# A change to a kernel

A Trainium2 kernel in raw Bass. Each change is traced through the code before it is run; then its result is given, and at the end why.

## The inputs

From the reference program:

~~~python
D_MODEL = 1024
BATCH = 1
SEQ = 2048
DEPTH = 1
POOL_WINDOWS = (2, 4, 8, 16)
POOL_GROUP = D_MODEL // 16
D_A = POOL_GROUP * len(POOL_WINDOWS)
N_HEADS = 8
HEAD_DIM = 64
D_B = N_HEADS * HEAD_DIM
Q_BLOCK = 128
SSM_GROUP = 16
D_C = D_MODEL // 4
SSM_GROUPS = D_C // SSM_GROUP
SSM_STATE = 64
DT_MIN = 0.001
DT_MAX = 0.1
DEEPNORM_ALPHA = (2.0 * DEPTH) ** 0.25
DEEPNORM_BETA = (8.0 * DEPTH) ** -0.25
LN_EPS = 1e-5
N_BRANCHES = 3
IN_SIZES = (D_A, D_A,
            D_B, D_B, D_B,
            N_HEADS,
            D_B,
            D_C, D_C,
            N_BRANCHES * D_MODEL)
IN_SPLITS = tuple(int(v) for v in np.cumsum(IN_SIZES)[:-1])
D_IN = int(sum(IN_SIZES))
F_OFFSET = D_A * 2 + D_B * 3
kernel_name = "hybrid_pool_fox_s5_gated_deepnorm"
~~~

The reference program's inputs, by name, type and shape:

~~~text
x: float32 [1, 2048, 1024]
w_in: float32 [1, 1024, 6152]
b_in: float32 [1, 6152]
pool_w: float32 [1, 4, 64, 64]
pool_scale: float32 [1, 256]
ssm_a_re: float32 [1, 16, 64]
ssm_a_im: float32 [1, 16, 64]
ssm_log_dt: float32 [1, 16]
ssm_b_re: float32 [1, 16, 64, 16]
ssm_b_im: float32 [1, 16, 64, 16]
ssm_c_re: float32 [1, 16, 16, 64]
ssm_c_im: float32 [1, 16, 16, 64]
ssm_d: float32 [1, 256]
w_glu: float32 [1, 256, 256]
b_glu: float32 [1, 256]
w_up_a: float32 [1, 256, 1024]
w_up_b: float32 [1, 512, 1024]
w_up_c: float32 [1, 256, 1024]
w_out: float32 [1, 1024, 1024]
ln_g: float32 [1, 1024]
ln_b: float32 [1, 1024]
~~~

## The kernel

This version passes the check below. Parts that the changes do not touch are left out, as marked.

~~~python
from contextlib import ExitStack
import numpy as np
import concourse.bass as bass
from concourse import mybir
F32 = mybir.dt.float32
F32R = mybir.dt.float32r
BF16 = mybir.dt.bfloat16
ACT = mybir.ActivationFunctionType
ALU = mybir.AluOpType
AX_X = mybir.AxisListType.X
P = 128
D = 1024
S = 2048
KT = D // P
HALF = S // 2
BANK = 512
NCH = HALF // BANK
WINDOWS = (2, 4, 8, 16)
HEADS = 8
HD = 64
D_B = HEADS * HD
D_C = D // 4
GROUPS, GC = 16, 16
TAU = 8
CHUNKS = HALF // TAU
ALPHA = 2.0 ** 0.25
EPS = 1e-5
T_ZC, T_ZA, T_SIL, T_QKV, T_GATE = 2, 2, 8, 12, 24
T_SIL0 = T_ZC + T_ZA
T_QKV0 = T_SIL0 + T_SIL
T_HALF = T_QKV0 + T_QKV
F_LOW = 32
TWO_PI = 6.283185307179586
# ... lines 34 to 46 stand in the diff
        def sem(name):
            return ctx.enter_context(nc.semaphore(name))
        wf_raw = sb("wf_raw", [P, KT, HEADS])
# ... lines 50 to 64 stand in the diff
        zs_y = zs_flat.rearrange("p (t c) -> p t c", t=TAU)
        glu_v = zs_flat.rearrange("p (e t) -> p e t", e=2)
# ... lines 67 to 73 stand in the diff
        kern = xw[0:GC, :, 0:P]
        fcum = m_in[0:HEADS].rearrange("p g c -> p (g c)")
        bx, by, cx, cy, bb, bw = (sb(n, [P, GROUPS, GC]) for n in ("bx", "by", "cx", "cy", "bb", "bw"))
        dT = sb("dT", [GC, GROUPS])
# ... lines 78 to 92 left out
        z_stored = [sem(f"z_stored{i}") for i in range(2)]
# ... lines 94 to 104 left out
        uses, at = {}, 0
        for hf in range(2):
            first = (("pool", 4), ("in_table", 4), ("kern", 4), ("v", 4))
# ... lines 108 to 244 left out
        def _(dve):
# ... lines 246 to 330 left out
            def state_inputs(hf):
# ... lines 332 to 335 left out
                for i in range(4):
                    ps = bank("v", hf, i)
                    src = ps[:].rearrange("p (g c) -> p g c", g=4)
# ... lines 339 to 629 left out
        def _(pool):
# ... lines 631 to 725 left out
            for hf in range(2):
# ... lines 727 to 741 left out
                for j in reversed(range(6)):
                    d = 1 << j
                    n = CHUNKS // (2 * d) - 1
                    combine(hf, j, slice(3 * d, 3 * d + 2 * d * (n - 1) + 1, 2 * d),
                            slice(2 * d, 2 * d + 2 * d * (n - 1) + 1, 2 * d), n)
# ... lines 747 to 754 stand in the diff
            pool.wait_ge(pool_stored, 64)
            pool.wait_ge(glu_stored, 64)
            pool.wait_ge(f_stored, 16)
def fill_plan():
# ... lines 759 to 770 left out
    ends, splits, done = {s: [] for s in slots}, {s: [] for s in slots}, 0
    splits["start"].append(1)
    for n, s in enumerate(slots):
        before, done = done, done + counts[s]
# ... lines 775 to 781 left out
Q_TILES = S // P
PHASE_HEADS = HEADS // 2
G_TILES = T_GATE // PHASE_HEADS
FILL_SHORT = (9, 6)
# ... lines 786 to 792 stand in the diff
            return ctx.enter_context(nc.sbuf_tensor(name, shape, dt))
        def sem(name):
            return ctx.enter_context(nc.semaphore(name))
# ... lines 796 to 807 stand in the diff
        row_sum = sb("row_sum", [P, Q_TILES])
# ... lines 809 to 817 left out
        gw_loaded = [sem(f"gw_loaded{i}") for i in range(2)]
        passed = [sem(f"passed{i}") for i in range(3)]
        g_stored = [sem(f"g_stored{i}") for i in range(NCH)]
# ... lines 821 to 840 stand in the diff
            w_rows = io["w_tiles"].rearrange("m p (k c) -> (m p) k c", c=P)
            def load_w(first_row, par):
                sp.dma_start(gw_raw[par][:], w_rows[bass.ds(first_row, P)]).then_inc(gw_loaded[par], 16)
            def store(row, now, m2, c):
                sp.wait_ge(g_ready, m2 + (NCH + 1))
# ... lines 846 to 852 left out
            for phase in range(2):
                now = (1 - phase) * HALF
                m0 = phase * T_GATE
                with sp.Fori(0, T_GATE // 2 - 1) as i:
                    for u in range(2):
                        for c in range(NCH):
                            store(i * (2 * P) + u * P, now, i * 4 + (m0 * 2 + 2 * u + c), c)
                        sp.wait_ge(g_done, i * 4 + (m0 * 2 + 2 * u + 2))
# ... lines 861 to 867 stand in the diff
                        if phase == 0 and u == 1:
                            sp.wait_ge(x_lo_used, NCH * T_GATE - NCH + c + 1)
                            for k in range(0, KT, 2):
                                rows = io["xT"][k * P:(k + 2) * P].rearrange("(k p) t -> p k t", p=P)
# ... lines 872 to 878 stand in the diff
                sp.wait_ge(g_stored[c], 16 * (2 * T_GATE + 1))
            sp.wait_ge(early_loaded, 16 * EARLY)
        @block.gpsimd
        def _(pool):
            def load_kq(q_row):
                for half in (slice(0, HD), slice(HD, P)):
                    pool.dma_start(k_ll[half].bitcast(F32), scr["qkvT"][bass.ds(q_row + D_B, HD)]).then_inc(kq_loaded, 16)
                    pool.dma_start(q_st[half].bitcast(F32), scr["qkvT"][bass.ds(q_row, HD)]).then_inc(kq_loaded, 16)
            def load_v(q_row):
                pool.dma_start(vT[:], scr["qkvT"][bass.ds(q_row + 2 * D_B, HD)]).then_inc(v_loaded, 16)
            def load_f(h):
                pool.dma_start(f_row[:], scr["fcum"][bass.ds(h, 1)].partition_broadcast(P)).then_inc(f_loaded, 16)
            def store_y(h8, row, p):
                pool.wait_ge(y_ready, h8 + (p + 1))
                pool.dma_start(scr["mixT"][bass.ds(row, HD), p * 2 * P:(p + 1) * 2 * P],
                               y_out[p % 2][:]).then_inc(y_stored, 16)
# ... lines 895 to 903 stand in the diff
                pool.wait_ge(s_full, h * S_PIECES + S_PIECES)
                load_kq(h * HD + HD)
                store_y(h * 8, h * HD + 2 * P, 6)
                load_v(h * HD + HD)
                pool.wait_ge(s_free, h * S_PIECES + S_PIECES)
# ... lines 909 to 923 stand in the diff
                act.wait_ge(gw_loaded[j % 2], at(G_TILES * 8, 16 * (j // 2 + 1)))
                act.activation(gw_hi[j % 2][:], gw_raw[j % 2][:], ACT.Copy).then_inc(gw_split_hi, 1)
            def gates(at, in_phase, slot):
                for j in w_splits[slot]:
                    split_w(at, j)
                for piece in fill_ends[slot]:
                    j, c = divmod(piece, NCH)
                    act.wait_ge(g_done, at(G_TILES * NCH, piece + 1))
                    act.wait_ge(g_stored[c], at(G_TILES * 16, 16 * (j + 1)))
                    act.sem_inc(passed[0])
                    act.activation(g_out[c][:], g_ps[c][:], ACT.Tanh, scale=0.5,
                                   bias=g_bias[:, bass.ds(in_phase(G_TILES, j), 1)]).then_inc(g_ready, 1)
            def low_rows(at, p):
                act.wait_ge(o_full, at(8, p + 1))
                act.activation(o_low[:], o_ps[HD:P, 0, :], ACT.Copy).then_inc(o_low_ready, 1)
            def split_kq(loaded):
                act.wait_ge(kq_loaded, loaded)
                act.activation(k_hh[:], k_ll[:].bitcast(F32), ACT.Copy).then_inc(k_hi, 1)
                act.activation(q_tmp[HD:P], q_st[HD:P].bitcast(F32), ACT.Copy, scale=HD ** -0.5).then_inc(q_hi_tmp, 1)
# ... lines 943 to 953 stand in the diff
                        for k in range(KT):
# ... lines 955 to 961 stand in the diff
                                   ACT.Copy).then_inc(t_hi, 1)
                gates(at, in_phase, "start")
                for t in range(Q_TILES):
                    act.wait_ge(max_ready, at(Q_TILES, t + 1))
                    row = s_sb[t % 2][:, 0:(t + 1) * P]
                    act.activation(row, row, ACT.Exp, bias=neg_max[t % 2][:],
                                   accum_out=row_sum[:, t:t + 1]).then_inc(p_ready, 1)
                    gates(at, in_phase, (t, 0))
                    if t % 2 == 0 and t >= 2:
                        low_rows(at, t // 2 - 1)
                    for j, (n, k0, keys) in enumerate(pieces(t)):
                        if j:
                            gates(at, in_phase, (t, j))
                        act.wait_ge(t_full, at(PT_USES, n + 3))
                        act.activation(pt_hi[:, k0 // P:(k0 + keys) // P, (t % 2) * P:(t % 2 + 1) * P],
# ... lines 977 to 983 stand in the diff
        @block.vector
        def _(dve):
            def split_w(at, j):
                dve.wait_ge(gw_split_hi, at(G_TILES, j + 1))
                dve.tensor_tensor(gw_lo[j % 2][:], gw_raw[j % 2][:], gw_hi[j % 2][:].bitcast(F32),
                                  ALU.subtract).then_inc(gw_split, 1)
# ... lines 990 to 1008 left out
            def split_kq(n):
                dve.wait_ge(k_hi, n)
                dve.tensor_tensor(k_ll[:], k_ll[:].bitcast(F32), k_hh[:].bitcast(F32),
                                  ALU.subtract).then_inc(k_lo, 1)
                dve.wait_ge(q_hi_tmp, n)
                dve.scalar_tensor_tensor(q_st[HD:P], q_st[HD:P].bitcast(F32), HD ** -0.5, q_tmp[HD:P].bitcast(F32),
                                         ALU.mult, ALU.subtract).then_inc(q_lo, 1)
            def before(phase):
# ... lines 1017 to 1019 left out
                else:
                    for c in range(NCH):
                        for k in range(KT):
                            cols = slice(c * BANK, (c + 1) * BANK)
# ... lines 1024 to 1030 stand in the diff
                    dve.tensor_tensor(v8[:, :, HD:], t_ps[b][:].rearrange("p (t d) -> p t d", t=8),
                                      v8[:, :, 0:HD].bitcast(F32), ALU.subtract).then_inc(t_lo, 1)
                for j in w_splits["start"]:
                    split_w(at, j)
                dve.wait_ge(f_loaded, at(16, 16))
                logits(at, 0)
                for t in range(Q_TILES):
                    if t + 1 < Q_TILES:
                        logits(at, t + 1)
                    for j in w_splits[t, 0]:
                        split_w(at, j)
                    if t % 2 == 0 and t >= 2:
                        output(at, t // 2 - 1)
                    if t % 2 == 1:
                        dve.wait_ge(p_ready, at(Q_TILES, t + 1))
                        dve.reciprocal(row_inv[:, t - 1:t + 1], row_sum[:, t - 1:t + 1]).then_inc(inv_ready, 1)
                    for n, k0, keys in pieces(t):
                        dve.wait_ge(t_hi, at(PT_USES, n + 3))
                        part = (slice(None), slice(k0 // P, (k0 + keys) // P), slice((t % 2) * P, (t % 2 + 1) * P))
                        dve.tensor_tensor(pt_lo[part], t_ps[n % 2][:, 0:keys].rearrange("p (k q) -> p k q", q=P),
# ... lines 1051 to 1057 stand in the diff
            phases(dve, before, body)
        @block.tensor
        def _(pe):
            def queries(at, t, part=slice(None)):
                for n, k0, keys in pieces(t)[part]:
                    if n >= 3:
                        pe.wait_ge(s_free, at(S_PIECES, n - 2))
# ... lines 1065 to 1082 left out
            def values(at, p):
# ... lines 1084 to 1093 left out
                pe.sem_inc(passed[2])
                for a in range(2):
# ... lines 1096 to 1106 stand in the diff
                            piece, r = divmod(filled[0], 3 * KT)
                            j, c = divmod(piece, NCH)
                            k, (w, x) = ((r, (gw_hi, x_lo)) if r < KT else
# ... lines 1110 to 1146 left out
                            values(at, t // 2 - 1)
                        turn(at, t, fill)
# ... lines 1149 to 1178 stand in the diff
        ln_g, ln_b = sb("ln_g", [P, D]), sb("ln_b", [P, D])
        stats = [sb(f"stats{m}", [P, 2, 6]) for m in range(2)]
# ... lines 1181 to 1183 left out
        u_ps = [ctx.enter_context(nc.psum_tensor(f"u_ps{i}", [P, 4, BLOCK], F32)) for i in range(2)]
        h_ps = [ctx.enter_context(nc.psum_tensor(f"h_ps{m}", [P, D], F32)) for m in range(2)]
# ... lines 1186 to 1198 stand in the diff
            body(0, True, False)
# ... lines 1200 to 1208 stand in the diff
            def load_mix(b):
                for g in range(YG):
                    for dst, src in ((mix[g], scr["mixT"]), (sil[g], scr["silT"])):
                        rows = src[g * (D // YG):(g + 1) * (D // YG)].rearrange("(k p) t -> p k t", p=P)
                        sp.dma_start(dst[:], rows[:, :, bass.ds(b * BLOCK, BLOCK)]).then_inc(mix_loaded[g], 16)
            gates = scr["gateT"].rearrange("(g d p) t -> d p g t", g=3, p=P)
            def load_gate(b, d):
                sp.dma_start(gate[d % RING][:], gates[d][:, :, bass.ds(b * BLOCK, BLOCK)]
                             ).then_inc(gate_loaded[d % RING], 16)
# ... lines 1218 to 1227 stand in the diff
                load_wu(i)
            def body(b, first, last):
                if not first and not last:
                    sp.wait_ge(y_split, b * YG + YG)
                    load_mix(b + 1)
                for d in range(KT):
                    sp.wait_ge(m_split, b * KT + (d + 1))
                    if d + RING < KT:
                        load_gate(b, d + RING)
                    elif not last:
                        load_gate(b + 1, d + RING - KT)
                    if first and d < KT // 2:
                        for k in range(2 * d, 2 * d + 2):
                            sp.dma_start(wo_raw[:, k, :], io["w_out"][:, k, :]).then_inc(wo_loaded[k // 2], 16)
                if first:
                    load_mix(1)
            blocks(sp, body)
        @block.scalar
        def _(act):
# ... lines 1247 to 1257 stand in the diff
            def root(b, m):
                act.wait_ge(h_var, b * 2 + (m + 1))
                act.activation(rstd[m][:], mean_var[m][:, 1:2], ACT.Sqrt).then_inc(h_root, 1)
            def body(b, first, last):
                for d in range(KT):
                    if first:
                        if d + EARLY < KT:
                            split_wu(d + EARLY)
                    elif d == 3:
                        root(b - 1, 1)
                    act.wait_ge(merged, b * KT + (d + 1))
                    act.activation(m_hi[:, d], gate[d % RING][:, 0], ACT.Copy, scale=0.5).then_inc(m_high, 1)
                    if first and d >= KT // 2:
# ... lines 1271 to 1297 stand in the diff
                                         ALU.subtract).then_inc(m_split, 1)
# ... lines 1299 to 1328 left out
            def body(b, first, last):
                if not first:
                    residual(b - 1, 1)
                for d in range(KT):
                    dve.wait_ge(lifted, b * KT + (d + 1))
                    dve.wait_ge(gate_loaded[d % RING], b * 32 + 16 * (d // RING + 1))
# ... lines 1335 to 1340 stand in the diff
                        normalise(b - 1, 1).then_inc(h_norm, 1)
                    g = gate[d % RING]
                    dve.wait_ge(weighted, b * KT + (d + 1))
                    dve.tensor_tensor(g[:, 0], g[:, 0], g[:, 1], ALU.add).then_inc(part_sum, 1)
                    if d:
                        split_m(b, d - 1)
                    dve.wait_ge(part_sum, b * KT + (d + 1))
# ... lines 1348 to 1362 stand in the diff
            done = BLOCKS * 8
            normalise(BLOCKS - 1, 1).then_inc(h_rstd, 1)
            dve.wait_ge(ln_loaded, 32)
# ... lines 1366 to 1370 left out
        def _(pe):
            def body(b, first, last):
                for d in range(KT):
                    if first:
                        pe.wait_ge(wu_split, d + 1)
                    if not first or d >= 2:
                        pe.wait_ge(weighted, b * KT + (d - 1))
                    for n, (k0, k1) in enumerate(BRANCH_K):
# ... lines 1379 to 1385 stand in the diff
                    mm.then_inc(lifted, 1)
                if not first:
                    pe.wait_ge(h_sum, b * 2)
                for m in range(2):
                    tok = slice(m * P, (m + 1) * P)
                    for k in range(KT):
# ... lines 1392 to 1398 stand in the diff
                                               w[:, k, c * BANK:(c + 1) * BANK], start=(k == 0 and j == 0),
# ... lines 1400 to 1403 left out
        def _(pool):
            def load_x(b, m):
                pool.dma_start(x_t[m][:], io["x_tok"][bass.ds(b * BLOCK + m * P, P)]).then_inc(xt_loaded[m], 16)
            def finish(b, m, last):
                pool.wait_ge(h_norm, b * 2 + (m + 1))
                if not (last and m == 1):
                    pool.tensor_tensor(x_t[m][:], x_t[m][:], ln_g[:], ALU.mult).then_inc(h_scaled, 1)
                    pool.wait_ge(h_scaled, b * 2 + (m + 1))
                    pool.tensor_tensor(x_t[m][:], x_t[m][:], ln_b[:], ALU.add).then_inc(h_out, 1)
                    pool.wait_ge(h_out, b * 2 + (m + 1))
                pool.dma_start(out[bass.ds(b * BLOCK + m * P, P)], x_t[m][:]).then_inc(out_stored[m], 16)
                pool.wait_ge(out_stored[m], b * 16 + 16)
                if not last:
                    load_x(b + 1, m)
# ... lines 1418 to 1431 stand in the diff
            pool.dma_start(ln_b[:], io["ln_b"].partition_broadcast(P)).then_inc(ln_loaded, 16)
            pool.wait_ge(ln_loaded, 32)
            blocks(pool, body)
def prelude(nc, ident, ident_b, mask):
    with nc.semaphore("made") as made, nc.Block() as block:
# ... lines 1437 to 1447 left out
SCRATCH = {"zcT": (D_C, S), "mixT": (D, S), "silT": (D, S), "qkvT": (3 * D_B, S), "gateT": (3 * D, S), "fcum": (HEADS, S)}
def hybrid_trunk(nc, io, out, stages=3):
    scr = {n: nc.dram_tensor(n, shape, F32, kind="Internal").ap() for n, shape in SCRATCH.items()}
    with ExitStack() as ctx:
        ident = ctx.enter_context(nc.sbuf_tensor("ident", [P, P], F32))
        mask = ctx.enter_context(nc.sbuf_tensor("mask", [P, P], BF16))
        ident_b = ctx.enter_context(nc.sbuf_tensor("ident_b", [P, P], BF16))
# ... lines 1455 to 1471 stand in the diff
    (za, ga, q, k, v, zf, gb, zc, gc, zg) = np.split(np.arange(cuts[-1]), cuts[:-1])
# ... lines 1473 to 1497 left out
def kernel(**inputs):
# ... lines 1499 to 1502 left out
    io = {n: nc.dram_tensor(f"in_{n}", a.shape, F32, kind="ExternalInput").ap() for n, a in arrays.items()}
# ... lines 1504 to 1507 left out
~~~

## The check

Each version is built for the chip and then run in the instruction-level simulator with its race detector on. The run must end, and the outputs must be finite and agree with the reference within bounds. A version can fail by a data race, a semaphore race, a deadlock, NaN or inf, wrong values, a read of memory that it has not written, or a refusal by the build. The simulator fills memory that was never written with NaN and refuses most reads of bytes that still belong to an earlier tile.

## Change 1, to the kernel above

~~~diff
--- before.py
+++ after.py
@@ -34,13 +34,45 @@
 PI_A = 6.28125
 PI_B = 0.0019350051879882812
 PI_C = TWO_PI - PI_A - PI_B
-EARLY = 3
+EARLY, EARLY_SPLIT = 3, 2
+BLOCK, YG = 2 * P, 4
+KEPT_BYTES = 4 * 2 * (16 + S // 2)
 ROUND = 1.5 * 2.0 ** 23
 def low_with_raw(nc, ctx, name, shape):
     low = ctx.enter_context(nc.sbuf_tensor(name, shape, F32R))
     raw = nc.alloc_sbuf_tensor_at(name + "_raw", shape, F32, offset=nc.sbuf_base - 4 * int(np.prod(shape[1:])))
     return low, raw
-def stage_project(nc, io, scr, ident, x_hi, x_lo, x_raw, w_hi, w_lo, w_raw):
+class Kept:
+    def __init__(self, nc, ctx, early_at):
+        homes = [nc.sbuf_base + i * KEPT_BYTES for i in range(4)]
+        ctx.enter_context(nc.sbuf_tensor("kept", [P, 4, KEPT_BYTES // 4], F32))
+        def at(name, home, shape, dt=F32, skip=0):
+            return nc.alloc_sbuf_tensor_at(name, shape, dt, offset=homes[home] + skip)
+        def sem(name):
+            return ctx.enter_context(nc.semaphore(name))
+        self.scratch = at("scratch", 0, [P, 2, HALF])
+        self.tmp = at("tmp", 1, [P, 2, 16 + HALF])
+        self.pool_u = [at(f"pool_u{i}", 2, [P, 16 + HALF], skip=i * 4 * (16 + HALF)) for i in range(2)]
+        self.xw = at("xw", 3, [P, GROUPS, CHUNKS + 1])
+        self.k_ll = at("k_ll", 0, [P, S], F32R)
+        self.q_st = at("q_st", 1, [P, S], F32R)
+        self.f_row = at("f_row", 2, [P, S])
+        self.vT = at("vT", 3, [HD, S])
+        self.q_tmp = at("q_tmp", 3, [P, S], F32R)
+        self.mix = [at(f"mix{g}", 0, [P, KT // YG, BLOCK], skip=g * 8 * P * (KT // YG)) for g in range(YG)]
+        self.sil = [at(f"sil{g}", 1, [P, KT // YG, BLOCK], skip=g * 8 * P * (KT // YG)) for g in range(YG)]
+        self.y_hi = at("y_hi", 2, [P, KT, BLOCK], F32R)
+        self.y_lo = at("y_lo", 3, [P, KT, BLOCK], F32R)
+        self.wu_at = early_at - 4 * KT * KT * P
+        self.wu_hi = nc.alloc_sbuf_tensor_at("wu_hi", [P, KT, KT, P], F32R, offset=self.wu_at)
+        self.early_raw = nc.alloc_sbuf_tensor_at("early_raw", [P, EARLY, KT, P], F32, offset=early_at)
+        self.early_lo = [nc.alloc_sbuf_tensor_at(f"wu_lo{i}", [P, KT, P], F32R, offset=early_at + i * KT * P * 4)
+                         for i in range(EARLY)]
+        self.kq_loaded, self.v_loaded, self.row_loaded = sem("kq_loaded"), sem("v_loaded"), sem("row_loaded")
+        self.mix_loaded = [sem(f"mix_loaded{g}") for g in range(YG)]
+        self.prod, self.y_high, self.y_split = sem("prod"), sem("y_high"), sem("y_split")
+        self.wu_high, self.wu_split = sem("wu_high"), sem("wu_split")
+def stage_project(nc, io, scr, kept, ident, x_hi, x_lo, x_raw, w_hi, w_lo, w_raw):
     with ExitStack() as ctx:
         def sb(name, shape, dt=F32):
             return ctx.enter_context(nc.sbuf_tensor(name, shape, dt))
@@ -50,15 +82,15 @@
         wf_st = sb("wf_st", [P, KT, P], F32R)
         f_bias = sb("f_bias", [HEADS, 1])
         bias = sb("bias", [P, T_HALF])
-        scratch = sb("scratch", [P, 2, HALF])
+        scratch = kept.scratch
         sig = sb("sig", [P, HALF])
         zout = [sb(f"zout{i}", [P, HALF]) for i in range(2)]
-        pool_u = [sb(f"pool_u{i}", [P, 16 + HALF]) for i in range(2)]
+        pool_u = kept.pool_u
         carry = sb("carry", [P, 2, 16])
         pool_w = sb("pool_w", [P, 2, P])
         pool_s = sb("pool_s", [P, 2])
         pool_edge = sb("pool_edge", [P, 2, 16])
-        tmp = sb("tmp", [P, 2, 16 + HALF])
+        tmp = kept.tmp
         pool_a, pool_b = tmp[:, 0, :], tmp[:, 1, :]
         zs = sb("zs", [P, 2, HALF])
         zs_flat = zs[:].rearrange("p j n -> p (j n)")
@@ -67,7 +99,7 @@
         u_sb = sb("u_sb", [P, GROUPS, CHUNKS])
         yT = u_sb[:].rearrange("p g c -> p (g c)").rearrange("p (j t) -> p j t", j=2)
         xs = sb("xs", [P, GROUPS, CHUNKS + 1])
-        xw = sb("xw", [P, GROUPS, CHUNKS + 1])
+        xw = kept.xw
         m_in = sb("m_in", [P, GROUPS, P])
         m_out = sb("m_out", [P, GROUPS, TAU + 1, GC])
         toep = sb("toep", [P, GROUPS, P])
@@ -747,8 +779,18 @@
                 pool.nop().then_inc(scanned, 1)
                 if hf == 1:
                     store_pooled(now, 1)
+                    stored = 8 * (T_SIL + T_QKV) + 8 * T_SIL
+                    pool.wait_ge(z_stored[0], stored + 16 * (D_B // P // 2) + 16)
+                    for half in (slice(0, HD), slice(HD, P)):
+                        pool.dma_start(kept.k_ll[half].bitcast(F32), scr["qkvT"][D_B:D_B + HD]).then_inc(kept.kq_loaded, 16)
+                        pool.dma_start(kept.q_st[half].bitcast(F32), scr["qkvT"][0:HD]).then_inc(kept.kq_loaded, 16)
+                    pool.wait_ge(z_stored[0], stored + 16 * (2 * D_B // P // 2) + 16)
+                    pool.dma_start(kept.vT[:], scr["qkvT"][2 * D_B:2 * D_B + HD]).then_inc(kept.v_loaded, 16)
                     pool.wait_ge(f_done, 1)
                     pool.dma_start(scr["fcum"], fcum).then_inc(f_stored, 16)
+                    pool.wait_ge(f_stored, 16)
+                    pool.wait_ge(pool_stored, 64)
+                    pool.dma_start(kept.f_row[:], scr["fcum"][0:1].partition_broadcast(P)).then_inc(kept.row_loaded, 16)
                 for e in range(2):
                     pool.wait_ge(glu_out, 2 * hf + e + 1)
                     store_mix(D_C + D_B + e * P, now, glu_v[:, e, :], glu_stored)
@@ -786,7 +828,7 @@
 FILL_START, FILL_END, FILL_TAIL, FILL_BETWEEN = 30, 16, 22, 3
 S_PIECES = sum(-(-(t + 1) // 4) for t in range(Q_TILES))
 PT_USES = 2 + S_PIECES
-def stage_attend(nc, io, scr, ident, ident_b, mask, x_hi, x_lo, x_raw, gw_hi, gw_lo, gw_raw, early_raw, early_at):
+def stage_attend(nc, io, scr, kept, ident, ident_b, mask, x_hi, x_lo, x_raw, gw_hi, gw_lo, gw_raw):
     fill_counts, fill_ends, w_splits = fill_plan()
     with ExitStack() as ctx:
         def sb(name, shape, dt=F32):
@@ -796,12 +838,8 @@
         g_bias = sb("g_bias", [P, T_GATE])
         g_out = [sb(f"g_out{i}", [P, BANK]) for i in range(NCH)]
         k_hh = sb("k_hh", [P, S], F32R)
-        k_ll = sb("k_ll", [P, S], F32R)
-        q_st = sb("q_st", [P, S], F32R)
-        q_tmp = sb("q_tmp", [P, S], F32R)
-        vT = sb("vT", [HD, S])
+        k_ll, q_st, q_tmp, vT, f_row = kept.k_ll, kept.q_st, kept.q_tmp, kept.vT, kept.f_row
         v_st = sb("v_st", [P, Q_TILES, 2 * HD], F32R)
-        f_row = sb("f_row", [P, S])
         s_sb = [sb(f"s_sb{i}", [P, S]) for i in range(2)]
         mx = [sb(f"mx{i}", [P, 4]) for i in range(2)]
         neg_max = [sb(f"neg_max{i}", [P, 1]) for i in range(2)]
@@ -821,20 +859,20 @@
         y_stored, y_free = sem("y_stored"), sem("y_free")
         x2_loaded = [[sem(f"x2_loaded{c}_{k}") for k in range(0, KT, 2)] for c in range(NCH)]
         x_lo_used, early_loaded = sem("x_lo_used"), sem("early_loaded")
-        (x2_hi, x2_split, gb_loaded, gb_half, gw_split_hi, gw_split, g_done, g_ready, kq_loaded, v_loaded, f_loaded, k_hi,
+        (x2_hi, x2_split, gb_loaded, gb_half, gw_split_hi, gw_split, g_done, g_ready, k_hi,
          k_lo, q_hi_tmp, q_hi, q_lo, s_full, s_free, max_ready, p_ready, t_full, t_hi, t_lo, inv_ready, o_full,
          o_low_ready, o_sum, y_ready) = (
             sem(n) for n in (
-                "x2_hi", "x2_split", "gb_loaded", "gb_half", "gw_split_hi", "gw_split", "g_done", "g_ready", "kq_loaded",
-                "v_loaded", "f_loaded", "k_hi", "k_lo", "q_hi_tmp", "q_hi", "q_lo", "s_full", "s_free", "max_ready",
+                "x2_hi", "x2_split", "gb_loaded", "gb_half", "gw_split_hi", "gw_split", "g_done", "g_ready", "k_hi", "k_lo", "q_hi_tmp", "q_hi", "q_lo", "s_full", "s_free", "max_ready",
                 "p_ready", "t_full", "t_hi", "t_lo", "inv_ready", "o_full", "o_low_ready", "o_sum", "y_ready"))
+        kq_loaded, v_loaded, f_loaded = kept.kq_loaded, kept.v_loaded, kept.row_loaded
         def pieces(t):
             n0 = sum(-(-(a + 1) // 4) for a in range(t))
             keys = (t + 1) * P
             return [(n0 + j, j * BANK, min(BANK, keys - j * BANK)) for j in range(-(-keys // BANK))]
         def pieces_to(t):
             return pieces(t)[-1][0] + 1
-        assert nc.sbuf_base <= early_at
+        assert nc.sbuf_base <= kept.wu_at + 4 * (KT - EARLY_SPLIT) * KT * P
         block = ctx.enter_context(nc.Block())
         @block.sync
         def _(sp):
@@ -861,7 +899,7 @@
                         load_w(i * (2 * P) + (T_HALF + u + 2) * P, u)
                 if phase == 1:
                     for i in range(EARLY):
-                        sp.dma_start(early_raw[:, i].rearrange("p k c -> p (k c)"), io["w_up"][i]
+                        sp.dma_start(kept.early_raw[:, i].rearrange("p k c -> p (k c)"), io["w_up"][i]
                                      ).then_inc(early_loaded, 16)
                 for u in range(2):
                     for c in range(NCH):
@@ -872,7 +910,14 @@
                                 sp.dma_start(x_raw[:, k:k + 2, c * BANK:(c + 1) * BANK],
                                              rows[:, :, c * BANK:(c + 1) * BANK]).then_inc(x2_loaded[c][k // 2], 16)
                         store((T_GATE - 2 + u) * P, now, (m0 + T_GATE - 2 + u) * 2 + c, c)
-                    if phase == 0 or u == 0:
+                    if phase == 1 and u == 0:
+                        sp.wait_ge(s_full, HEADS * S_PIECES)
+                        sp.wait_ge(y_stored, 16 * (HEADS * 8 - 7))
+                        for g in range(YG):
+                            for dst, src in ((kept.mix[g], scr["mixT"]), (kept.sil[g], scr["silT"])):
+                                rows = src[g * (D // YG):(g + 1) * (D // YG)].rearrange("(k p) t -> p k t", p=P)
+                                sp.dma_start(dst[:], rows[:, :, 0:BLOCK]).then_inc(kept.mix_loaded[g], 16)
+                    if phase == 0:
                         sp.wait_ge(g_done, (m0 + T_GATE - 1 + u) * 2)
                         load_w((T_HALF + u) * P, u)
             for c in range(NCH):
@@ -895,9 +940,6 @@
                 pool.wait_ge(y_stored, h8 * 16 + 16 * (p + 1))
                 pool.sem_inc(y_free, 1)
             pool.sem_inc(y_free, 2)
-            load_kq(0)
-            load_v(0)
-            load_f(0)
             with pool.Fori(0, HEADS - 1) as h:
                 for p in range(6):
                     store_y(h * 8, h * HD + 2 * P, p)
@@ -909,15 +951,13 @@
                 load_f(h + 1)
                 store_y(h * 8, h * HD + 2 * P, 7)
             for p in range(8):
-                if p == 6:
-                    pool.wait_ge(s_full, HEADS * S_PIECES)
-                    load_kq(HEADS * HD)
                 store_y((HEADS - 1) * 8, (HEADS - 1) * HD + 2 * P, p)
         def phases(eng, before, body):
             for phase in range(2):
                 before(phase)
-                with eng.Fori(0, PHASE_HEADS) as i:
-                    body(lambda k, c: i * k + (c + phase * PHASE_HEADS * k), lambda k, c: i * k + c)
+                with eng.Fori(0, PHASE_HEADS - phase) as i:
+                    body(lambda k, c: i * k + (c + phase * PHASE_HEADS * k), lambda k, c: i * k + c, False)
+            body(lambda k, c: (HEADS - 1) * k + c, lambda k, c: (PHASE_HEADS - 1) * k + c, True)
         @block.scalar
         def _(act):
             def split_w(at, j):
@@ -943,11 +983,11 @@
                 act.activation(q_st[0:HD], q_st[0:HD].bitcast(F32), ACT.Copy, scale=HD ** -0.5).then_inc(q_hi, 1)
             def before(phase):
                 if phase == 0:
+                    split_kq(64)
+                    act.sem_inc(gw_split_hi, 1)
                     act.wait_ge(gb_loaded, 16)
                     act.activation(g_bias[:], g_bias[:], ACT.Copy, scale=0.5).then_inc(gb_half, 1)
                     act.wait_ge(gb_half, 1)
-                    act.sem_inc(gw_split_hi, 1)
-                    split_kq(64)
                 else:
                     act.wait_ge(g_done, NCH * T_GATE)
                     for c in range(NCH):
@@ -955,7 +995,7 @@
                             cols = slice(c * BANK, (c + 1) * BANK)
                             act.wait_ge(x2_loaded[c][k // 2], 16)
                             act.activation(x_hi[:, k, cols], x_raw[:, k, cols], ACT.Copy).then_inc(x2_hi, 1)
-            def body(at, in_phase):
+            def body(at, in_phase, last):
                 for b in range(2):
                     act.wait_ge(t_full, at(PT_USES, b + 1))
                     act.activation(v_st[:, 8 * b:8 * b + 8, 0:HD], t_ps[b][:].rearrange("p (t d) -> p t d", t=8),
@@ -977,7 +1017,15 @@
                                        t_ps[n % 2][:, 0:keys].rearrange("p (k q) -> p k q", q=P),
                                        ACT.Copy).then_inc(t_hi, 1)
                 gates(at, in_phase, "end")
-                split_kq(at(64, 128))
+                if last:
+                    act.wait_ge(early_loaded, 16 * EARLY)
+                    for i in range(EARLY_SPLIT):
+                        act.activation(kept.wu_hi[:, KT - 1 - i], kept.early_raw[:, i], ACT.Copy).then_inc(kept.wu_high, 1)
+                    for g in range(YG):
+                        act.wait_ge(kept.prod, g + 1)
+                        act.activation(group(kept.y_hi, g), kept.mix[g][:], ACT.Copy).then_inc(kept.y_high, 1)
+                else:
+                    split_kq(at(64, 128))
                 low_rows(at, 7)
                 gates(at, in_phase, "tail")
             phases(act, before, body)
@@ -1024,7 +1072,7 @@
                             dve.wait_ge(x2_hi, c * KT + k + 1)
                             dve.tensor_tensor(x_lo[:, k, cols], x_raw[:, k, cols], x_hi[:, k, cols].bitcast(F32),
                                               ALU.subtract).then_inc(x2_split, 1)
-            def body(at, in_phase):
+            def body(at, in_phase, last):
                 for b in range(2):
                     dve.wait_ge(t_hi, at(PT_USES, b + 1))
                     v8 = v_st[:, 8 * b:8 * b + 8, :]
@@ -1051,7 +1099,14 @@
                                           pt_hi[part].bitcast(F32), ALU.subtract).then_inc(t_lo, 1)
                 for j in w_splits["end"]:
                     split_w(at, j)
-                split_kq(at(1, 2))
+                if last:
+                    for i in range(EARLY_SPLIT):
+                        dve.wait_ge(kept.wu_high, i + 1)
+                        dve.tensor_tensor(kept.early_lo[i][:], kept.early_raw[:, i],
+                                          kept.wu_hi[:, KT - 1 - i].bitcast(F32), ALU.subtract).then_inc(kept.wu_split, 1)
+                    split_y(dve, kept, 0)
+                else:
+                    split_kq(at(1, 2))
                 output(at, 7)
                 for j in w_splits["tail"]:
                     split_w(at, j)
@@ -1096,11 +1151,7 @@
                     last = pe.transpose(o_ps[0:HD, 1, a * P:(a + 1) * P],
                                         row_inv[:, 2 * p + a:2 * p + a + 1].broadcast_to([P, HD]), ident[:])
                 last.then_inc(o_full, 1)
-            pe.sem_inc(g_ready, NCH)
-            for phase in range(2):
-                with pe.Fori(0, PHASE_HEADS) as i:
-                    def at(k, c):
-                        return i * k + (c + phase * PHASE_HEADS * k)
+            def head(at, phase):
                     filled = [0]
                     def fill(slot):
                         for _ in range(fill_counts[slot]):
@@ -1149,30 +1200,41 @@
                     fill("end")
                     values(at, 7)
                     fill("tail")
-BLOCK = 2 * P
+            pe.sem_inc(g_ready, NCH)
+            for phase in range(2):
+                with pe.Fori(0, PHASE_HEADS - phase) as i:
+                    head(lambda k, c: i * k + (c + phase * PHASE_HEADS * k), phase)
+            head(lambda k, c: (HEADS - 1) * k + c, 1)
 BLOCKS = S // BLOCK
 RING = 4
-WO_POOL = 5
-YG = 4
 BRANCH_K = ((0, 2), (2, 6), (6, 8))
-def stage_merge(nc, io, scr, out, early_raw, early_at):
+def group(t, g):
+    return t[:, g * (KT // YG):(g + 1) * (KT // YG)]
+def split_y(dve, kept, b):
+    def finish(g):
+        dve.wait_ge(kept.y_high, b * YG + (g + 1))
+        dve.tensor_tensor(group(kept.y_lo, g), kept.mix[g][:], group(kept.y_hi, g).bitcast(F32),
+                          ALU.subtract).then_inc(kept.y_split, 1)
+    for g in range(YG):
+        dve.wait_ge(kept.mix_loaded[g], b * 32 + 32)
+        dve.tensor_tensor(kept.mix[g][:], kept.mix[g][:], kept.sil[g][:], ALU.mult).then_inc(kept.prod, 1)
+        if g:
+            finish(g - 1)
+    finish(YG - 1)
+def stage_merge(nc, io, scr, kept, out):
     with ExitStack() as ctx:
         def sb(name, shape, dt=F32):
             return ctx.enter_context(nc.sbuf_tensor(name, shape, dt))
         def sem(name):
             return ctx.enter_context(nc.semaphore(name))
-        wu_hi, wo_hi = sb("wu_hi", [P, KT, KT, P], F32R), sb("wo_hi", [P, KT, D], F32R)
-        wu_lo = [nc.alloc_sbuf_tensor_at(f"wu_lo{i}", [P, KT, P], F32R, offset=early_at + i * KT * P * 4)
-                 for i in range(EARLY)]
-        wu_raw = [early_raw[:, i] for i in range(EARLY)]
+        wu_hi, wo_hi = kept.wu_hi, sb("wo_hi", [P, KT, D], F32R)
+        wu_lo, wu_raw = list(kept.early_lo), [kept.early_raw[:, i] for i in range(EARLY)]
         for i in range(EARLY, KT):
             low, raw = low_with_raw(nc, ctx, f"wu_lo{i}", [P, KT, P])
             wu_lo.append(low)
             wu_raw.append(raw[:])
         wo_lo, wo_raw = low_with_raw(nc, ctx, "wo_lo", [P, KT, D])
-        mix = [sb(f"mix{g}", [P, KT // YG, BLOCK]) for g in range(YG)]
-        sil = [sb(f"sil{g}", [P, KT // YG, BLOCK]) for g in range(YG)]
-        y_hi, y_lo = sb("y_hi", [P, KT, BLOCK], F32R), sb("y_lo", [P, KT, BLOCK], F32R)
+        mix, sil, y_hi, y_lo = kept.mix, kept.sil, kept.y_hi, kept.y_lo
         m_hi, m_lo = sb("m_hi", [P, KT, BLOCK], F32R), sb("m_lo", [P, KT, BLOCK], F32R)
         gate = [sb(f"gate{i}", [P, 3, BLOCK]) for i in range(RING)]
         x_t = [sb(f"x_t{m}", [P, D]) for m in range(2)]
@@ -1186,13 +1248,14 @@
         wu_loaded = [sem(f"wu_loaded{i}") for i in range(EARLY, KT)]
         wo_loaded = [sem(f"wo_loaded{i}") for i in range(KT // 2)]
         gate_loaded = [sem(f"gate_loaded{i}") for i in range(RING)]
-        mix_loaded = [sem(f"mix_loaded{g}") for g in range(YG)]
+        mix_loaded, prod, y_high, y_split = kept.mix_loaded, kept.prod, kept.y_high, kept.y_split
+        wu_high, wu_split = kept.wu_high, kept.wu_split
         xt_loaded = [sem(f"xt_loaded{m}") for m in range(2)]
         out_stored = [sem(f"out_stored{m}") for m in range(2)]
-        (ln_loaded, passed, wu_high, wu_split, wo_high, wo_split, wo_split_v, prod, y_high, y_split, lifted, weighted, part_sum, merged,
+        (ln_loaded, passed, wo_high, wo_split, lifted, weighted, part_sum, merged,
          m_high, m_split, h_full, h_sum, h_stats, h_mean, h_var, h_root, h_rstd, h_norm, h_scaled, h_out) = (
             sem(n) for n in (
-                "ln_loaded", "passed", "wu_high", "wu_split", "wo_high", "wo_split", "wo_split_v", "prod", "y_high", "y_split", "lifted",
+                "ln_loaded", "passed", "wo_high", "wo_split", "lifted",
                 "weighted", "part_sum", "merged", "m_high", "m_split", "h_full", "h_sum", "h_stats", "h_mean",
                 "h_var", "h_root", "h_rstd", "h_norm", "h_scaled", "h_out"))
         def blocks(eng, body):
@@ -1200,9 +1263,7 @@
             with eng.Fori(1, BLOCKS - 1) as b:
                 body(b, False, False)
             body(BLOCKS - 1, False, True)
-        def group(t, g):
-            return t[:, g * (KT // YG):(g + 1) * (KT // YG)]
-        assert nc.sbuf_base <= early_at
+        assert nc.sbuf_base <= kept.wu_at
         block = ctx.enter_context(nc.Block())
         @block.sync
         def _(sp):
@@ -1218,10 +1279,9 @@
             def load_wu(i):
                 sp.dma_start(wu_raw[i].rearrange("p k c -> p (k c)"), io["w_up"][i]
                              ).then_inc(wu_loaded[i - EARLY], 16)
-            load_mix(0)
             load_gate(0, 0)
+            load_wu(EARLY)
             load_gate(0, 1)
-            load_wu(EARLY)
             for d in range(2, RING):
                 load_gate(0, d)
             for i in range(EARLY + 1, KT):
@@ -1247,11 +1307,11 @@
             def split_wu(i):
                 if i >= EARLY:
                     act.wait_ge(wu_loaded[i - EARLY], 16)
-                act.activation(wu_hi[:, i], wu_raw[i], ACT.Copy).then_inc(wu_high, 1)
+                act.activation(wu_hi[:, KT - 1 - i], wu_raw[i], ACT.Copy).then_inc(wu_high, 1)
             def split_wo(k):
                 act.wait_ge(wo_loaded[k // 2], 32)
                 act.activation(wo_hi[:, k], wo_raw[:, k], ACT.Copy).then_inc(wo_high, 1)
-            def split_y(b):
+            def high_y(b):
                 for g in range(YG):
                     act.wait_ge(prod, b * YG + (g + 1))
                     act.activation(group(y_hi, g), mix[g][:], ACT.Copy).then_inc(y_high, 1)
@@ -1271,27 +1331,19 @@
                         for k in range(2 * d - KT, 2 * d - KT + 2):
                             split_wo(k)
                 if not last:
-                    split_y(b + 1)
+                    high_y(b + 1)
                 root(b, 0)
-            for i in range(EARLY):
+            for i in range(EARLY_SPLIT, EARLY):
                 split_wu(i)
-            split_y(0)
             blocks(act, body)
             root(BLOCKS - 1, 1)
         @block.vector
         def _(dve):
             def low(dst, src, hi, done):
                 dve.tensor_tensor(dst, src, hi.bitcast(F32), ALU.subtract).then_inc(done, 1)
-            def split_y(b):
-                def finish(g):
-                    dve.wait_ge(y_high, b * YG + (g + 1))
-                    low(group(y_lo, g), mix[g][:], group(y_hi, g), y_split)
-                for g in range(YG):
-                    dve.wait_ge(mix_loaded[g], b * 32 + 32)
-                    dve.tensor_tensor(mix[g][:], mix[g][:], sil[g][:], ALU.mult).then_inc(prod, 1)
-                    if g:
-                        finish(g - 1)
-                finish(YG - 1)
+            def low_wu(i):
+                dve.wait_ge(wu_high, i + 1)
+                low(wu_lo[i][:], wu_raw[i], wu_hi[:, KT - 1 - i], wu_split)
             def split_m(b, d):
                 dve.wait_ge(m_high, b * KT + (d + 1))
                 dve.scalar_tensor_tensor(m_lo[:, d], gate[d % RING][:, 0], 0.5, m_hi[:, d].bitcast(F32), ALU.mult,
@@ -1335,6 +1387,8 @@
                     flat = gate[d % RING][:].rearrange("p g t -> p (g t)")
                     dve.scalar_tensor_tensor(flat, flat, 1.0, u_ps[d % 2][:, 0:3].rearrange("p g t -> p (g t)"),
                                              ALU.add, ALU.mult).then_inc(weighted, 1)
+                    if first and d + EARLY < KT:
+                        low_wu(d + EARLY)
                     if not first and d == 3:
                         moments(b - 1, 1)
                     if not first and d == 5:
@@ -1348,15 +1402,16 @@
                     dve.tensor_tensor(g[:, 0], g[:, 0], g[:, 2], ALU.add).then_inc(merged, 1)
                 split_m(b, KT - 1)
                 if first:
-                    for k in range(WO_POOL, KT):
+                    for k in range(KT):
                         dve.wait_ge(wo_high, k + 1)
-                        low(wo_lo[:, k], wo_raw[:, k], wo_hi[:, k], wo_split_v)
+                        low(wo_lo[:, k], wo_raw[:, k], wo_hi[:, k], wo_split)
                 if not last:
-                    split_y(b + 1)
+                    split_y(dve, kept, b + 1)
                 residual(b, 0)
                 moments(b, 0)
                 normalise(b, 0).then_inc(h_norm, 1)
-            split_y(0)
+            for i in range(EARLY_SPLIT, EARLY):
+                low_wu(i)
             blocks(dve, body)
             residual(BLOCKS - 1, 1)
             moments(BLOCKS - 1, 1)
@@ -1379,7 +1434,7 @@
                         for k in range(k0, k1):
                             if d == 0 and k % (KT // YG) == 0:
                                 pe.wait_ge(y_split, b * YG + (k // (KT // YG) + 1))
-                            hi, lo = wu_hi[:, d, k, :], wu_lo[d][:, k, :]
+                            hi, lo = wu_hi[:, KT - 1 - d, k, :], wu_lo[d][:, k, :]
                             for j, (w, y) in enumerate(((hi, y_hi), (lo, y_hi), (hi, y_lo))):
                                 mm = pe.matmul(u_ps[d % 2][:, n, :], w, y[:, k, :],
                                                start=(k == k0 and j == 0), stop=(k == k1 - 1 and j == 2))
@@ -1392,7 +1447,7 @@
                         if m == 0:
                             pe.wait_ge(m_split, b * KT + (k + 1))
                             if first:
-                                pe.wait_ge(*((wo_split, k + 1) if k < WO_POOL else (wo_split_v, k + 1 - WO_POOL)))
+                                pe.wait_ge(wo_split, k + 1)
                         for j, (y, w) in enumerate(((m_hi, wo_hi), (m_hi, wo_lo), (m_lo, wo_hi))):
                             for c in range(2):
                                 mm = pe.matmul(h_ps[m][:, c * BANK:(c + 1) * BANK], y[:, k, tok],
@@ -1418,14 +1473,6 @@
             def body(b, first, last):
                 for m in range(2):
                     finish(b, m, last)
-            for i in range(KT):
-                pool.wait_ge(wu_high, i + 1)
-                pool.tensor_tensor(wu_lo[i][:], wu_raw[i], wu_hi[:, i].bitcast(F32),
-                                   ALU.subtract).then_inc(wu_split, 1)
-            for k in range(WO_POOL):
-                pool.wait_ge(wo_high, k + 1)
-                pool.tensor_tensor(wo_lo[:, k], wo_raw[:, k], wo_hi[:, k].bitcast(F32),
-                                   ALU.subtract).then_inc(wo_split, 1)
             for m in range(2):
                 load_x(0, m)
             pool.dma_start(ln_g[:], io["ln_g"].partition_broadcast(P)).then_inc(ln_loaded, 16)
@@ -1455,17 +1502,17 @@
         prelude(nc, ident, ident_b, mask)
         top = nc.sbuf_base + nc.sbuf_bytes_remaining
         early_at = top - EARLY * KT * P * 4
-        early_raw = nc.alloc_sbuf_tensor_at("early_raw", [P, EARLY, KT, P], F32, offset=early_at)
+        kept = Kept(nc, ctx, early_at)
         with ExitStack() as x_ctx:
             x_hi = x_ctx.enter_context(nc.sbuf_tensor("x_hi", [P, KT, HALF], F32R))
             x_lo, x_raw = low_with_raw(nc, x_ctx, "x_lo", [P, KT, HALF])
             w_hi = [x_ctx.enter_context(nc.sbuf_tensor(f"w_hi{i}", [P, KT, P], F32R)) for i in range(2)]
             w_lo, w_raw = zip(*(low_with_raw(nc, x_ctx, f"w_lo{i}", [P, KT, P]) for i in range(2)))
-            stage_project(nc, io, scr, ident, x_hi, x_lo, x_raw, w_hi, w_lo, w_raw)
+            stage_project(nc, io, scr, kept, ident, x_hi, x_lo, x_raw, w_hi, w_lo, w_raw)
             if stages > 1:
-                stage_attend(nc, io, scr, ident, ident_b, mask, x_hi, x_lo, x_raw, w_hi, w_lo, w_raw, early_raw, early_at)
+                stage_attend(nc, io, scr, kept, ident, ident_b, mask, x_hi, x_lo, x_raw, w_hi, w_lo, w_raw)
         if stages > 2:
-            stage_merge(nc, io, scr, out, early_raw, early_at)
+            stage_merge(nc, io, scr, kept, out)
 def lay_out(inputs):
     a = {k: np.asarray(v)[0] for k, v in inputs.items()}
     cuts = np.cumsum([256, 256, D_B, D_B, D_B, HEADS, D_B, D_C, D_C, 3 * D])
~~~

### Trace

1. The main hunks, in diff order:
   - Constants and `Kept`: four homes of `KEPT_BYTES` = 4·2·1040 = 8320 bytes, plus `wu_hi` below `early_at`, `early_raw`, `early_lo` and shared semaphores.
   - Project: `scratch`, `tmp`, `pool_u`, `xw` move into homes 0, 1, 2, 3.
   - Project's pool: loads head 0's `k_ll`, `q_st`, `vT`, `f_row` early.
   - Attend: signature, kept tensors, kept load semaphores, weaker space assertion.
   - Attend's sp: mix/sil loads of block 0 in phase 1, u == 0. The last `load_w` changes from `phase == 0 or u == 0` to `phase == 0`.
   - Attend's pool: the three initial loads and the final dummy `load_kq` go.
   - `phases`: phase 1 loops three times, then one unrolled last head with `last=True`.
   - act and dve: in the last head the two early `wu` splits and `split_y` replace `split_kq`.
   - PE: `head` function, with the same split of the loop.
   - Merge: kept tensors, reversed `wu_hi` index, pool splits moved to dve, `WO_POOL` gone.
   - Top level: `Kept` is built and passed.

2. Home sizes. `k_ll` and `q_st` take 2048·4 = 8192. `xw` takes 16·129·4 = 8256. `tmp` takes 8320, and the two `pool_u` take 4160 each. Four mix groups at skip 8·128·2 = 2048 end at 8192, and `y_hi` takes 8·256·4 = 8192. All are at most 8320. `vT` (partitions 0–63) and `q_tmp` share home 3, but the printed `q_tmp` uses are `[HD:P]`, so they are disjoint.

3. Does the early k/q load read stored rows? `stored` = 8·20 + 64 = 224: ten even-parity stores of half 0, then four of the sil tiles. K's first tile is QKV tile 4, the third even one: 224 + 48, equal to 224 + 16·2 + 16. V's first tile is number 8, the fifth even one: 224 + 80, equal to 224 + 64 + 16. The arithmetic agrees with two alternating buffers. Whether the last readers of `scratch` and `xw` are done lies in left-out lines, so nothing is claimed there.

4. `f_row` covers `pool_u`. The lines before it are `wait_ge(f_stored, 16)` and `wait_ge(pool_stored, 64)`; these order the DRAM read of fcum and the pooled stores first. The Trainium skill's page on DMA says a dependent DMA must wait for the full completion count, and this does.

5. k/q counts with the dummy gone. Pool loads head 0 in project (64) and heads 1 to 7 in the loop, total 512. The last `split_kq(at(64, 128))` runs in head 6: 6·64 + 128 = 512. Head 7 takes the `last` branch and skips it. This pair is consistent.

6. Mix/sil over `k_ll`/`q_st`. sp waits `s_full` ≥ 8·S_PIECES, so all query matmuls are complete. It then waits `y_stored` ≥ 16·57, the 57th store, which is head 7, p = 0, the columns 0:256 that are read. `y_hi` over `f_row` is written after `prod`, which dve raises after its logits. `y_lo` over `vT`: the transposes were finished by `t_full`, then `t_hi`, before dve got here.

7. Can sp block act while waiting for `s_full`? Tile 22's stores precede it. Tile 23's gate activations wait `g_stored[c]` for the preceding tile only, so these two waits form no cycle.

8. Now the changed `load_w` condition. What did the removed phase-1 load feed? Loads on `gw_loaded[0]`: the loop `Fori(0, T_GATE // 2 - 1)` gives 11 per phase (tiles 2, 4, …, 22), and phase 0's tail gives one. Before the change, phase 1's tail gave one more. With x initial counts (in left-out lines), before: x + 11 + 1 + 11 + 1 = x + 24. After: x + 23.

9. The consumer is `split_w` on act: `act.wait_ge(gw_loaded[j % 2], at(G_TILES * 8, 16 * (j // 2 + 1)))`, with G_TILES = 6, so the step is 48 per head. Which j run? The split lists are partly left out, but the counts fix them. act starts with one `sem_inc(gw_split_hi, 1)`, and dve waits `gw_split_hi` ≥ `at(6, j + 1)`. `splits["start"].append(1)` makes j = 1 first in each head. In head 1 that needs 6 + 2 = 8, and act will have made 1 + (splits in head 0) + 1. So head 0 must make six splits: j = 1 to 6, where 6 is the next head's tile 0. With only five, the count would be 7 and the passing kernel would hang.

10. What is x? In head 0, j = 2 waits `gw_loaded[0]` ≥ 32 and uses tile 2, the first loop load. With x = 0 it would also need tile 4, whose load waits `g_done` for tile 2's gates, a cycle. So x is at least 1. At head 3, j = 6 waits 3·48 + 64 = 208 = 13·16, and x + 11 + 1 = 13 with x = 1. A larger x would let each wait pass one load early, a race in the passing kernel. So x = 1.

11. Head 7, j = 6: the wait is 7·48 + 64 = 400 = 25·16. Before the change: 1 + 24 = 25 loads, met exactly by the dummy load. After: 24 loads, value 384. Is that split skipped in the last head? `gates` runs `for j in w_splits[slot]: split_w(at, j)` without looking at `last`, and `gates(at, in_phase, ...)` is still called for every slot. dve likewise keeps `for j in w_splits["end"]` and `["tail"]` outside the `last` branch. Neither `fill_plan` nor `split_w` has a hunk. The only `load_w` left in the tail is under `if phase == 0:`.

12. Hence act stops in head 7 at 384 < 400. Nothing else printed raises `gw_loaded[0]`. dve then waits `gw_split_hi` for ever. sp waits `g_stored`, or `s_full` if act stops early. The block cannot end.

13. Remaining places. The merge reverses `wu_hi` consistently in act, dve and PE. Early splits i = 0, 1 are in attend, i = 2 before `blocks`, and 3 to 7 at d = 0 to 4. PE's wait `wu_split` ≥ d + 1 for d = 3 is fed after `weighted` of d = 0, so no cycle arises. wo splits k = 0 to 7 all run on dve after the first block's d loop and before PE needs them.

14. Ranking: the missing 25th load is certain on any schedule once the last head is reached. A race on the project buffers cannot be shown from the printed lines. The forecast is a hang in attend's last head.

Verdict before the run: it deadlocks (chance of passing: 7 in 100).

### Result

The version deadlocked.

~~~text
DeadlockException: Deadlock detected!
simulate(): machine quiescent with 17 timeline(s) still parked — deadlock:
  core 0 I-3647: parked on SemWait { wait: SyncWait { sync_type: semaphore, id: 197, ant_name: Some("g_ready"), wait_mode: sem_ge_imm, wait_value: Some(97), wait_reg: None }, receive_overhead_ns: 0 }
  core 0 I-3832: parked on SemWait { wait: SyncWait { sync_type: semaphore, id: 214, ant_name: Some("y_ready"), wait_mode: sem_ge_imm, wait_value: Some(64), wait_reg: None }, receive_overhead_ns: 8 }
  core 0 I-4921: parked on SemWait { wait: SyncWait { sync_type: semaphore, id: 171, ant_name: Some("gw_loaded0"), wait_mode: sem_ge_imm, wait_value: Some(400), wait_reg: None }, receive_overhead_ns: 8 }
  core 0 I-6395: parked on SemWait { wait: SyncWait { sync_type: semaphore, id: 194, ant_name: Some("gw_split_hi"), wait_mode: sem_ge_imm, wait_value: Some(49), wait_reg: None }, receive_overhead_ns: 7 }
[cut]
~~~

## Trying a fix

Step 11 found it: `gw_loaded0` parked at 400 is act's j = 6 in head 7, one load short; `gw_split_hi` at 49 is dve behind it. The message is cut. The 25th load must return, placed before the `s_full` wait so no attention progress gates it.

~~~diff
--- before.py
+++ after.py
@@ -911,4 +911,7 @@
                                              rows[:, :, c * BANK:(c + 1) * BANK]).then_inc(x2_loaded[c][k // 2], 16)
                         store((T_GATE - 2 + u) * P, now, (m0 + T_GATE - 2 + u) * 2 + c, c)
+                    if phase == 0 or u == 0:
+                        sp.wait_ge(g_done, (m0 + T_GATE - 1 + u) * 2)
+                        load_w((T_HALF + u) * P, u)
                     if phase == 1 and u == 0:
                         sp.wait_ge(s_full, HEADS * S_PIECES)
@@ -918,7 +921,4 @@
                                 rows = src[g * (D // YG):(g + 1) * (D // YG)].rearrange("(k p) t -> p k t", p=P)
                                 sp.dma_start(dst[:], rows[:, :, 0:BLOCK]).then_inc(kept.mix_loaded[g], 16)
-                    if phase == 0:
-                        sp.wait_ge(g_done, (m0 + T_GATE - 1 + u) * 2)
-                        load_w((T_HALF + u) * P, u)
             for c in range(NCH):
                 sp.wait_ge(g_stored[c], 16 * (2 * T_GATE + 1))
~~~

The load restores 25 · 16 = 400, and its `g_done` wait of 94 protects `gw_raw[0]` as in the passing kernel. Phase 0 keeps its order, and the source row exists. No space total changes. The remaining risk is code the hang hid: the last head's early `wu` splits, `split_y` and the whole merge. Their printed waits agree, so a pass is likely. Chance of passing: 83 in 100.

The patched version passed the check.

The patched version passed, not run on a chip; this confirms that the missing load was the fault. The patch cures it, giving up the change's removal of that unused load; skipping the j = 6 split in the last head on scalar and vector should also do, since no gate tile follows that head; the tensor engine's waits on the splits stand in left-out lines. "so no attention progress gates it" is false: its `g_done` wait remains. The run had already passed `s_full`, so the placement is not shown to be needed.

## Why change 1 failed

A wait for at least a count is met only if the increments still issued add up to that count. Here the wait is `act.wait_ge(gw_loaded[j % 2], at(G_TILES * 8, 16 * (j // 2 + 1)))`. Before the change, `if phase == 0 or u == 0:` issued a load for a head after the last one, which met the unused split. In the failing version no printed line supplies a 25th increment, so a chip would hang too (not run).

The trace in hindsight. The forecast was right; steps 8 to 11 decided it. Step 12 is false in "sp waits `g_stored`, or `s_full` if act stops early": sync stands at `g_ready` ≥ 97. It had passed the waits on `s_full` and `y_stored`, so the question of step 7 is settled for this run. Step 1 is false in "weaker space assertion": the new bound `kept.wu_at + 4 * (KT - EARLY_SPLIT) * KT * P` is `early_at` - 32768 + 24576 = `early_at` - 8192, which is stricter than `early_at`; this has no part in the deadlock. Step 10 inferred the initial load count and step 9 the contents of the split lists, both resting on left-out lines; the parked values 400 and 49 agree with them. The overlays of steps 3, 4 and 6 drew no race report in the patched version.

To carry over. When a load or another increment is removed, even one whose data nobody uses, recount the highest wait on its semaphore. Either the remaining increments must still reach it, or the wait must be lowered (where its step does not need what was removed), or the steps that wait for it must go as well, on every engine.
